# Reordered attention-tail pipeline: early denominators and first normalise, later router loads, and logits moved relative to list products

A Trainium2 kernel in raw Bass, reviewed for correctness before it was run.

## The reference

~~~python
import math
import jax, jax.numpy as jnp
from jax import lax
import numpy as np
D_MODEL = 1024
BATCH = 1
SEQ = 1024
DEPTH = 1
N_MIXERS = 2
N_ATTN_LAYERS = (DEPTH + N_MIXERS - 1) // N_MIXERS
N_CONV_LAYERS = DEPTH // N_MIXERS
HEAD_DIM = 64
N_Q_HEADS = D_MODEL // HEAD_DIM
N_KV_HEADS = 4
GQA_GROUP = N_Q_HEADS // N_KV_HEADS
WINDOW = 128
Q_DIM = N_Q_HEADS * HEAD_DIM
KV_DIM = N_KV_HEADS * HEAD_DIM
QKV_DIM = Q_DIM + 2 * KV_DIM
NUM_BUCKETS = 32
MAX_EXACT = NUM_BUCKETS // 2
MAX_DISTANCE = 128
CONV_CHANNELS = D_MODEL
CONV_WIDTH = 31
N_EXPERTS = 32
TOP_K = 4
D_EXPERT = D_MODEL
SWIGLU_LIMIT = 7.0
SWIGLU_ALPHA = 1.702
EXPERT_BLOCK = 128
NORM_EPS = 1e-5
NEG_INF = -1e30
kernel_name = "hybrid_swa_conformer_moe_adaln"
def _rmsnorm(x, g):
    xf = x.astype(jnp.float32)
    y = xf * lax.rsqrt(jnp.mean(xf * xf, axis=-1, keepdims=True) + NORM_EPS)
    return (y * g.astype(jnp.float32)).astype(x.dtype)
def _layernorm(x, g, b):
    xf = x.astype(jnp.float32)
    mu = jnp.mean(xf, axis=-1, keepdims=True)
    var = jnp.mean(jnp.square(xf - mu), axis=-1, keepdims=True)
    y = (xf - mu) * lax.rsqrt(var + NORM_EPS)
    return (y * g.astype(jnp.float32) + b.astype(jnp.float32)).astype(x.dtype)
def _band_geometry():
    dist = jnp.arange(WINDOW)[:, None] + WINDOW - jnp.arange(2 * WINDOW)[None, :]
    n = jnp.maximum(dist, 0)
    nf = jnp.maximum(n, 1).astype(jnp.float32)
    large = MAX_EXACT + (jnp.log(nf / MAX_EXACT) / math.log(MAX_DISTANCE / MAX_EXACT)
                         * (NUM_BUCKETS - MAX_EXACT)).astype(jnp.int32)
    large = jnp.minimum(large, NUM_BUCKETS - 1)
    bucket = jnp.where(n < MAX_EXACT, n, large)
    return dist, bucket
def _rel_bias(table):
    _, bucket = _band_geometry()
    bias = table[bucket]
    return jnp.transpose(bias, (2, 0, 1)).reshape(N_KV_HEADS, GQA_GROUP, WINDOW, 2 * WINDOW)
def _sliding_window_attention(h, w_qkv, b_qkv, w_o, b_o, sinks, rel_bias):
    bsz, seq, _ = h.shape
    nb = seq // WINDOW
    qkv = h @ w_qkv + b_qkv
    q, k, v = jnp.split(qkv, [Q_DIM, Q_DIM + KV_DIM], axis=-1)
    q = q.reshape(bsz, nb, WINDOW, N_KV_HEADS, GQA_GROUP, HEAD_DIM) * (HEAD_DIM ** -0.5)
    k = k.reshape(bsz, nb, WINDOW, N_KV_HEADS, HEAD_DIM)
    v = v.reshape(bsz, nb, WINDOW, N_KV_HEADS, HEAD_DIM)
    pad = ((0, 0), (1, 0), (0, 0), (0, 0), (0, 0))
    kw = jnp.concatenate([jnp.pad(k, pad)[:, :-1], k], axis=2)
    vw = jnp.concatenate([jnp.pad(v, pad)[:, :-1], v], axis=2)
    scores = jnp.einsum('bnqhgd,bnshd->bnhgqs', q, kw).astype(jnp.float32)
    scores = scores + rel_bias.astype(jnp.float32)[None, None]
    dist, _ = _band_geometry()
    in_window = (dist >= 0) & (dist < WINDOW)
    key_pos = jnp.arange(nb)[:, None] * WINDOW + jnp.arange(2 * WINDOW)[None, :] - WINDOW
    valid = in_window[None] & (key_pos >= 0)[:, None, :]
    scores = jnp.where(valid[None, :, None, None], scores, NEG_INF)
    sink = sinks.astype(jnp.float32).reshape(N_KV_HEADS, GQA_GROUP)[None, None, :, :, None, None]
    sink = jnp.broadcast_to(sink, scores.shape[:-1] + (1,))
    probs = jax.nn.softmax(jnp.concatenate([scores, sink], axis=-1), axis=-1)[..., :-1]
    out = jnp.einsum('bnhgqs,bnshd->bnqhgd', probs.astype(vw.dtype), vw)
    return out.reshape(bsz, seq, Q_DIM) @ w_o + b_o
def _conformer_conv(h, w_in, b_in, w_dw, b_dw, ln_g, ln_b, w_out, b_out):
    u = h @ w_in + b_in
    a, g = jnp.split(u, 2, axis=-1)
    u = a * jax.nn.sigmoid(g)
    y = lax.conv_general_dilated(u, w_dw[:, None, :], window_strides=(1,),
                                 padding=[(CONV_WIDTH - 1, 0)],
                                 dimension_numbers=('NWC', 'WIO', 'NWC'),
                                 feature_group_count=CONV_CHANNELS) + b_dw
    y = jax.nn.silu(_layernorm(y, ln_g, ln_b))
    return y @ w_out + b_out
def _clamped_swiglu(u):
    glu, lin = jnp.split(u, 2, axis=-1)
    glu = jnp.minimum(glu, SWIGLU_LIMIT)
    lin = jnp.clip(lin, -SWIGLU_LIMIT, SWIGLU_LIMIT)
    return glu * jax.nn.sigmoid(SWIGLU_ALPHA * glu) * (lin + 1.0)
def _moe(h, w_r, b_r, w_in, b_in, w_out, b_out):
    bsz, seq, d = h.shape
    n_tok = bsz * seq
    n_slot = n_tok * TOP_K
    hf = h.reshape(n_tok, d)
    logits = hf @ w_r + b_r
    top_val, top_idx = lax.top_k(logits, TOP_K)
    gates = jax.nn.softmax(top_val.astype(jnp.float32), axis=-1).astype(h.dtype)
    flat_e = top_idx.reshape(-1)
    flat_t = jnp.repeat(jnp.arange(n_tok, dtype=jnp.int32), TOP_K)
    flat_g = gates.reshape(-1)
    order = jnp.argsort(flat_e)
    se = flat_e[order]
    counts = jnp.bincount(flat_e, length=N_EXPERTS)
    padded = (counts + EXPERT_BLOCK - 1) // EXPERT_BLOCK * EXPERT_BLOCK
    ustart = jnp.cumsum(counts) - counts
    pend = jnp.cumsum(padded)
    pstart = pend - padded
    dest = pstart[se] + jnp.arange(n_slot) - ustart[se]
    n_pad = n_slot + N_EXPERTS * EXPERT_BLOCK
    n_blk = n_pad // EXPERT_BLOCK
    tok_pad = jnp.zeros((n_pad,), jnp.int32).at[dest].set(flat_t[order])
    g_pad = jnp.zeros((n_pad,), h.dtype).at[dest].set(flat_g[order])
    blk_e = jnp.minimum(jnp.searchsorted(pend, jnp.arange(n_blk) * EXPERT_BLOCK, side='right'),
                        N_EXPERTS - 1)
    xs = hf[tok_pad].reshape(n_blk, EXPERT_BLOCK, d)
    def expert_block(args):
        xb, e = args
        u = xb @ w_in[e] + b_in[e]
        return _clamped_swiglu(u) @ w_out[e] + b_out[e]
    ys = lax.map(expert_block, (xs, blk_e)).reshape(n_pad, d)
    out = jnp.zeros((n_tok, d), h.dtype).at[tok_pad].add(ys * g_pad[:, None])
    return out.reshape(bsz, seq, d)
def setup_inputs(seed: int = 0) -> dict:
    key = jax.random.key(seed)
    ks = jax.random.split(key, 32)
    D, E, F = D_MODEL, N_EXPERTS, D_EXPERT
    nrm = lambda k, shape, s: jax.random.normal(k, shape, jnp.float32) * s
    return {
        "x": nrm(ks[0], (BATCH, SEQ, D), 1.0),
        "c": nrm(ks[1], (BATCH, D), 1.0),
        "w_mod": nrm(ks[2], (DEPTH, D, 6 * D), 0.5 * D ** -0.5),
        "b_mod": nrm(ks[3], (DEPTH, 6 * D), 0.02),
        "norm_mix_g": 1.0 + nrm(ks[4], (DEPTH, D), 0.02),
        "norm_ffn_g": 1.0 + nrm(ks[5], (DEPTH, D), 0.02),
        "attn_w_qkv": nrm(ks[6], (N_ATTN_LAYERS, D, QKV_DIM), D ** -0.5),
        "attn_b_qkv": nrm(ks[7], (N_ATTN_LAYERS, QKV_DIM), 0.02),
        "attn_w_o": nrm(ks[8], (N_ATTN_LAYERS, Q_DIM, D), Q_DIM ** -0.5),
        "attn_b_o": nrm(ks[9], (N_ATTN_LAYERS, D), 0.02),
        "attn_sinks": nrm(ks[10], (N_ATTN_LAYERS, N_Q_HEADS), 0.5),
        "rel_bias_table": nrm(ks[11], (NUM_BUCKETS, N_Q_HEADS), 0.5),
        "conv_w_in": nrm(ks[12], (N_CONV_LAYERS, D, 2 * CONV_CHANNELS), D ** -0.5),
        "conv_b_in": nrm(ks[13], (N_CONV_LAYERS, 2 * CONV_CHANNELS), 0.02),
        "conv_w_dw": nrm(ks[14], (N_CONV_LAYERS, CONV_WIDTH, CONV_CHANNELS), CONV_WIDTH ** -0.5),
        "conv_b_dw": nrm(ks[15], (N_CONV_LAYERS, CONV_CHANNELS), 0.02),
        "conv_ln_g": 1.0 + nrm(ks[16], (N_CONV_LAYERS, CONV_CHANNELS), 0.02),
        "conv_ln_b": nrm(ks[17], (N_CONV_LAYERS, CONV_CHANNELS), 0.02),
        "conv_w_out": nrm(ks[18], (N_CONV_LAYERS, CONV_CHANNELS, D), CONV_CHANNELS ** -0.5),
        "conv_b_out": nrm(ks[19], (N_CONV_LAYERS, D), 0.02),
        "router_w": nrm(ks[20], (DEPTH, D, E), D ** -0.5),
        "router_b": nrm(ks[21], (DEPTH, E), 0.01),
        "moe_w_in": nrm(ks[22], (DEPTH, E, D, 2 * F), D ** -0.5),
        "moe_b_in": nrm(ks[23], (DEPTH, E, 2 * F), 0.02),
        "moe_w_out": nrm(ks[24], (DEPTH, E, F, D), F ** -0.5),
        "moe_b_out": nrm(ks[25], (DEPTH, E, D), 0.02),
        "final_norm_g": 1.0 + nrm(ks[26], (D,), 0.02),
    }
def reference(x, c, w_mod, b_mod, norm_mix_g, norm_ffn_g, attn_w_qkv, attn_b_qkv, attn_w_o, attn_b_o,
              attn_sinks, rel_bias_table, conv_w_in, conv_b_in, conv_w_dw, conv_b_dw, conv_ln_g, conv_ln_b,
              conv_w_out, conv_b_out, router_w, router_b, moe_w_in, moe_b_in, moe_w_out, moe_b_out,
              final_norm_g):
    rel_bias = _rel_bias(rel_bias_table)
    c_act = jax.nn.silu(c)
    for i in range(DEPTH):
        mod = c_act @ w_mod[i] + b_mod[i]
        sh_m, sc_m, g_m, sh_f, sc_f, g_f = jnp.split(mod, 6, axis=-1)
        h = _rmsnorm(x, norm_mix_g[i]) * (1.0 + sc_m[:, None]) + sh_m[:, None]
        j = i // N_MIXERS
        if i % N_MIXERS == 0:
            m = _sliding_window_attention(h, attn_w_qkv[j], attn_b_qkv[j], attn_w_o[j], attn_b_o[j],
                                          attn_sinks[j], rel_bias)
        else:
            m = _conformer_conv(h, conv_w_in[j], conv_b_in[j], conv_w_dw[j], conv_b_dw[j],
                                conv_ln_g[j], conv_ln_b[j], conv_w_out[j], conv_b_out[j])
        x = x + g_m[:, None] * m
        h = _rmsnorm(x, norm_ffn_g[i]) * (1.0 + sc_f[:, None]) + sh_f[:, None]
        x = x + g_f[:, None] * _moe(h, router_w[i], router_b[i], moe_w_in[i], moe_b_in[i],
                                     moe_w_out[i], moe_b_out[i])
    return _rmsnorm(x, final_norm_g)
_drawn_inputs = setup_inputs
def setup_inputs(seed=0):
    import zlib
    import numpy as np
    out = dict(_drawn_inputs(seed))
    spreads = {}
    factors = {'norm_mix_g': 8.0,
     'norm_ffn_g': 3.404,
     'attn_b_qkv': 6.055,
     'attn_b_o': 5.728,
     'attn_sinks': 59.876,
     'router_b': 21.902,
     'moe_b_in': 8.0,
     'moe_b_out': 41.676,
     'final_norm_g': 7.717}
    for name, (base, spread) in spreads.items():
        noise = np.random.default_rng([zlib.crc32(name.encode()), seed]).standard_normal(out[name].shape)
        drawn = base * np.exp(spread * noise) if base else spread * noise
        out[name] = __import__('jax').numpy.asarray(drawn.astype(out[name].dtype))
    for name, factor in factors.items():
        out[name] = (out[name] * factor).astype(out[name].dtype)
    return out
~~~

## The kernel before

This version passed the check below.

Parts that the change does not touch are left out, as marked.

~~~python
import numpy as np
import concourse.bass as bass
from concourse import mybir
from contextlib import ExitStack
P = 128
D = 1024
SEQ = 1024
KT = D // P
TT = SEQ // P
HD = 64
NQ, NKV, GRP = 16, 4, 4
QKV = 1536
NBUCKET = 32
E = 32
TOPK = 4
F = 1024
EPS = 1e-5
NEG = -1e30
UNITS = TT * NKV
RROW = 3 * P
BY_RANK = (192, 184, 176, 176, 168, 168, 160, 152, 152, 152, 144, 144, 128, 128, 128, 128,
           120, 120, 120, 120, 120, 120, 112, 112, 112, 112, 104, 104, 104, 88, 88, 88)
RANKS = tuple(r // 2 if r % 2 == 0 else E - 1 - r // 2 for r in range(E))
WIDTHS = tuple(BY_RANK[k] for k in RANKS)
BASE = tuple(sum(WIDTHS[:r]) for r in range(E))
IDS = max(WIDTHS)
NOVER = (SEQ * TOPK + E * (P - 1)) // P
PIECE = 4096
NPIECE = 6
NRUN = 4
QUERY_HALVES = ((0, 64), (64, P))
NYG = 4
MCOLS = 512
NMOD = 6 * D // MCOLS
V_BMOD, V_GMIX, V_GFFN, V_BQKV, V_BO, V_N = 0, 48, 56, 64, 76, 84
# ... lines 36 to 41 left out
def program(nc, x, c, w_mod, vecs, w_qkv, w_o, sinks, rel_table, router_w, router_b,
# ... lines 43 to 46 left out
    ALU = mybir.AluOpType
    ACT = mybir.ActivationFunctionType
    AX = mybir.AxisListType
    ctx = ExitStack()
    with ctx:
        def sb(name, shape, dt=f32):
            return ctx.enter_context(nc.sbuf_tensor(name, shape, dt))
        def sem(name):
            return ctx.enter_context(nc.semaphore(name))
        bias_rows_d = nc.dram_tensor("bias_rows_d", [NQ, P, RROW], f32).ap()
        xn_d = nc.dram_tensor("xn_d", [SEQ, D], f32).ap()
        list_d = nc.dram_tensor("list_d", [E * SEQ + P, 1], u32).ap()
        acc_d = nc.dram_tensor("acc_d", [SEQ + 2 * P, D], f32).ap()
        gate_d = nc.dram_tensor("gate_d", [SEQ, E], f32).ap()
        yo_d = nc.dram_tensor("yo_d", [NOVER * P, D], f32).ap()
        ring = sb("ring", [P, NPIECE * PIECE])
        xr = sb("xr", [P, TT, D])
        U = sb("U", [P, 18432])
# ... lines 65 to 176 left out
        n_over = vecr[0:1, E:E + 1].bitcast(i32)
        brB = sb("brB", [P, E])
        wr = sb("wr", [P, KT, E])
        places_i = U[:, 15488:15488 + IDS].bitcast(i32)
        zeros_o = xg[:, 0, 0:256].bitcast(u32)
# ... lines 182 to 193 left out
        dest = U[:, 16576:16608].bitcast(u32)
        negm = sb("negm", [P, 2, GRP])
        dsk = sb("dsk", [P, 2, GRP])
        mx = sb("mx", [P, 2, GRP])
        rs = sb("rs", [P, 2, GRP])
        es = sb("es", [P, 2, GRP])
        den = sb("den", [P, 2, GRP])
        rec = sb("rec", [P, 2, GRP])
        ps = ctx.enter_context(nc.psum_tensor("ps", [P, 8 * 512], f32))
        def bank(b, n=1):
            return ps[:, 512 * b:512 * (b + n)]
        s_c = sem("c_loaded"); s_vec = sem("vecs_loaded")
        s_x = [sem(f"x_loaded{t}") for t in range(TT)]
        s_small = sem("bias_inputs_loaded"); s_bv = sem("v_bias_and_sinks_loaded"); s_router = sem("router_loaded")
        s_mod = [sem(f"mod_piece_loaded{b}") for b in range(4)]
        s_msum = sem("mod_summed"); s_modmm = sem("mod_product"); s_modT = sem("modT_ready")
# ... lines 210 to 220 left out
        s_sc = sem("scores_product"); s_sadd = sem("scores_biased"); s_nm = sem("negmax_ready")
        s_exp = sem("exps_ready"); s_nrm = sem("probs_normalised"); s_ptr = sem("probs_transposed")
        s_ptv = sem("probsT_ready"); s_pv = sem("pv_product"); s_km = sem("key_masks_ready")
        s_at = sem("attnT_ready")
        s_rec = sem("denominators_ready"); s_gt = sem("gated_ready"); s_dg = sem("diag_ready"); s_bc = sem("broadcast_product"); s_gB = sem("gates_broadcast"); s_xb = sem("x_plus_bias")
        s_op = sem("o_product"); s_x1 = sem("x1_ready"); s_sq2 = sem("squares2_done"); s_rstd2 = sem("rstd2_ready"); s_xn2 = sem("xn2_ready")
        s_xnd = [sem(f"xn_stored{b}") for b in range(2)]; s_x2 = sem("xn2_transposed"); s_h2a = sem("h2T_ready")
# ... lines 228 to 236 left out
        s_wl = [sem(f"piece_loaded{p}") for p in range(NPIECE)]
        s_idf = sem("lists_ready"); s_idp = sem("ids_product"); s_idx = sem("ids_ready")
        s_g = sem("rows_gathered"); s_xtp = sem("rows_transposed"); s_xT = sem("xT_ready")
        s_mm = sem("step_product"); s_je = sem("up_evacuated"); s_gr = sem("glu_ready"); s_sg = sem("sigmoid_ready")
# ... lines 241 to 255 left out
        NPART = 4
        def x_bank(t, h):
            return (2 * t + h) % 4 if t < 4 else 4 + h
        by_act = [n for n, g in enumerate(groups) if g[0] != "v"]
        by_dve = [n for n, g in enumerate(groups) if g[0] == "v"]
        mod_after = {5: (4,), 6: (5,), 7: (6,), 9: (7,), 11: (8,), 12: (9,), 13: (10,), 14: (11,)}
        gates_after = {15: range(KT), 16: range(KT, 2 * KT)}
        def group_bank(n):
            return bank(n % 4 if n < 16 else 2 + n % 2)
        scores_after = {17: 0, 18: 1}
        def wait_group_evacuated(eng, n):
            if groups[n][0] == "v":
                eng.wait_ge(s_qv, by_dve.index(n) + 1)
            else:
                eng.wait_ge(s_qa, by_act.index(n) + 1)
        def o_start(t):
            return max(2 * KT + 2 * t, 4 * (t + 1) + 1)
        q_late = {n: (n // 2, n % 2) for n in range(2 * KT)}
        o_half = {o_start(t) + h: (t, h) for t in range(TT) for h in range(2)}
        normed = {o_start(t) + 3: t for t in range(TT)}
        x2_half = {o_start(t) + 4 + h: (t, h) for t in range(TT) for h in range(2) if (t, h) != (TT - 1, 1)}
        logit_at = {o_start(t) + 6: t for t in range(TT - 1)}
        choose_at = {o_start(t) + 7: t for t in range(TT)}
        rank_at = {o_start(t) + 7: t for t in range(TT)}
        place_at = {o_start(t) + 8: t for t in range(TT)}
        STEPS = o_start(TT - 1) + 10
        LAST = TT - 1
        def choice_bank(t):
            return bank(0) if t == LAST else bank(3)
        def o_bank(t, h):
            return bank(1) if (t, h) == (LAST, 1) else bank(7 - 2 * h)
        def q_bank(n):
            return bank(7 - 2 * (n % 2))
        def head_at(place):
            return 2 * (place % 2) + place // 2
        def load_piece(eng, e, p, done):
            eng.dma_start(piece(p).rearrange("p (q n) -> p q n", q=NRUN),
                          moe_w[bass.ds(e, 1), p].rearrange("o q p n -> (o p) q n")).then_inc(done, 16)
        def load_runs(eng, e, p, first, end, done):
            eng.dma_start(piece(p).rearrange("p (q n) -> p q n", q=NRUN)[:, first:end, :],
                          moe_w[bass.ds(e, 1), p, first:end].rearrange("o q p n -> (o p) q n")).then_inc(done, 16)
        def loads_of(r, p):
            return (r + 2) * 16 if p == 0 else (r + 1) * 16
        def x_rounds(r):
            return 4 if wide(r) else 2
        def y_rounds(r):
            return [(0, 0), (0, 1), (1, 0), (1, 1)] if wide(r) else [(0, 0), (0, 1)]
        def rows_bank(r, q):
            return (4, 5, 7, 6)[q]
        x_done = [before(r, 2, 4) for r in range(E + 1)]
        y_done = [before(r, 2, 4) for r in range(E + 1)]
# ... lines 307 to 311 left out
        def _(sp):
# ... lines 313 to 349 left out
            for h in range(NQ):
                g, r = h // GRP, h % GRP
                place = g * GRP + (r % 2) * 2 + r // 2
                src = bass.AP(tensor=bias_rows_d.tensor, offset=h * P * RROW + P - 1, ap=[[RROW - 1, P], [1, 2 * P]])
                sp.dma_start(relT[:, place, :], src).then_inc(s_T, 16)
# ... lines 355 to 367 left out
            for t in range(TT - 2):
                store_x1(t)
                store_normed(t)
            sp.wait_ge(s_pv, UNITS)
            sp.wait_ge(s_sadd, UNITS)
            mb_v = moe_b.rearrange("(e i v) p -> v e i p", e=E, v=4)
            for v in range(4):
                sp.dma_start(mb4[v * E:(v + 1) * E, :].rearrange("e (i p) -> e i p", p=P), mb_v[v]).then_inc(s_mb, 16)
            sp.dma_start(fgB, final_g.partition_broadcast(P)).then_inc(s_late, 16)
            sp.dma_start(slots, slot_table.partition_broadcast(P)).then_inc(s_late, 16)
            store_normed(TT - 2)
            store_normed(TT - 1)
# ... lines 380 to 382 left out
            for r in range(E):
                e = sp.value_load(experts[:, r:r + 1], min_val=0, max_val=E - 1)
                for p in range(NPIECE):
                    if r:
                        spread = wide(r) and not wide(r - 1)
                        sp.wait_ge(s_mm, (r - 1) * 16 + (steps_spread if spread else steps_to)[p])
                    if r == 0 and p == 0:
                        load_runs(sp, e, 0, 0, 3, s_wl[0])
                        sp.wait_ge(s_g, gathers[1] * 16)
# ... lines 392 to 557 left out
        def _(act):
# ... lines 559 to 568 left out
            act.wait_ge(s_vT, 1)
            act.activation(vecT[:, :], bank(6)[:, 0:V_N], ACT.Copy).then_inc(s_vecT, 1)
            def squares(t):
                act.wait_ge(s_x[t], 16)
# ... lines 573 to 575 left out
            def tile_copy(t):
                act.wait_ge(s_xt, 2 * t + 1)
                act.activation(hT[:, 0:4, t * P:(t + 1) * P], bank(x_bank(t, 0)).rearrange("p (k n) -> p k n", k=4), ACT.Copy)\
                    .then_inc(s_hta, 1)
            def tile_evacuate(t):
                act.wait_ge(s_xt, 2 * t + 1)
                for k in range(4):
                    last = act.activation(hT[:, k, t * P:(t + 1) * P], bank(x_bank(t, 0))[:, k * P:(k + 1) * P],
                                          ACT.Identity, scale=Am[:, k:k + 1], bias=modT[:, k:k + 1])
                last.then_inc(s_hta, 1)
            for t in range(4):
                squares(t)
            for t in range(4):
                tile_copy(t)
            act.dma_start(bvB[:, :], vecs.rearrange("r n -> (r n)")[(V_BQKV + 10) * P:(V_BQKV + 12) * P]
                           .partition_broadcast(P)).then_inc(s_bv, 16)
            act.dma_start(sinkB[:, :], sinks.partition_broadcast(P)).then_inc(s_bv, 16)
            for t in range(4, TT):
                squares(t)
            act.wait_ge(s_sq, TT)
            def exps(u):
                act.wait_ge(s_nm, u + 1)
                for r in range(GRP):
                    act.activation(scores[:, u % 2, r, P:], scores[:, u % 2, r, P:], ACT.Exp,
                                   bias=negm[:, u % 2, r:r + 1], accum_out=rs[:, u % 2, r:r + 1])
                act.activation(es[:, u % 2, :], dsk[:, u % 2, :], ACT.Exp).then_inc(s_exp, 1)
            for n in by_act:
                kind, m, h = groups[n]
                act.wait_ge(s_qkv, n + 1)
                if kind == "k":
                    for z in range(2):
                        part = slice(64 * z, 64 * z + 64)
                        last = act.activation(kT[part, 2 * m + z, h * 512:h * 512 + 512], group_bank(n)[part, :], ACT.Identity,
                                              bias=vecT[part, V_BQKV + 8 + m:V_BQKV + 9 + m])
                else:
                    if m == 0:
                        act.wait_ge(s_msum, NMOD)
                    last = act.activation(qT[:, 0, m, :], group_bank(n), ACT.Identity, scale=0.125, bias=bq8[:, m:m + 1])
                last.then_inc(s_qa, 1)
                if n == 18:
                    exps(0)
                if n == 0:
                    act.wait_ge(s_coef, 1)
                    tile_evacuate(4)
                elif n == 1:
                    for t in range(5, TT):
                        tile_evacuate(t)
            act.dma_start(brB[:, :], router_b.partition_broadcast(P)).then_inc(s_router, 16)
            act.dma_start(wr[:, :, :], router_w.rearrange("(k p) n -> p k n", p=P)).then_inc(s_router, 16)
            def normalise(u):
                act.wait_ge(s_rec, u + 1)
                for r in range(GRP):
                    last = act.activation(scores[:, u % 2, r, P:], scores[:, u % 2, r, P:], ACT.Copy,
                                          scale=rec[:, u % 2, r:r + 1])
                last.then_inc(s_nrm, 1)
            def attn_evacuate(u):
                b, g = u // NKV, u % NKV
                act.wait_ge(s_pv, u + 1)
                act.activation(attnT[:, 2 * g:2 * g + 2, b * P:(b + 1) * P],
                               bank(6)[:, 0:256].rearrange("p (m n) -> p m n", m=2), ACT.Copy).then_inc(s_at, 1)
            def squares2(t):
                act.wait_ge(s_x1, 2 * t + 2)
                if t:
                    act.wait_ge(s_sq2, t)
                act.activation(junk2, xr[:, t, :], ACT.Square, accum_out=ss[:, TT + t:TT + t + 1]).then_inc(s_sq2, 1)
            def h2_evacuate(t, h):
                act.wait_ge(s_x2, 2 * t + h + 1)
                if t >= 2 and h == 0:
                    act.wait_ge(s_lg, t - 1)
                for k in range(4 * h, 4 * h + 4):
                    last = act.activation(h2T[:, t % 2, k, :], bank(2)[:, (k % 4) * P:(k % 4 + 1) * P], ACT.Identity,
                                          scale=Af[:, k:k + 1], bias=modT[:, 24 + k:25 + k])
                last.then_inc(s_h2a, 1)
            for u in range(STEPS):
                if u < UNITS:
                    normalise(u)
                if 2 <= u <= UNITS + 1:
                    attn_evacuate(u - 2)
                if u + 1 < UNITS:
                    exps(u + 1)
                if u - 1 in q_late:
                    m, z = q_late[u - 1]
                    act.wait_ge(s_qkv, len(groups) + u)
                    act.activation(qT[:, 1, m, z * 256:z * 256 + 256], q_bank(u - 1)[:, 0:256], ACT.Identity, scale=0.125,
                                   bias=bq8[:, m:m + 1])\
                        .then_inc(s_qa, 1)
                if u in normed:
                    squares2(normed[u])
                if u - 1 in x2_half:
                    h2_evacuate(*x2_half[u - 1])
            act.wait_ge(s_lv, 1)
            act.activation(gates[:, :, :], gates[:, :, :], ACT.Exp).then_inc(s_ge, 1)
            def rows_evacuate(r, q):
                act.wait_ge(s_xtp, x_done[r] + q + 1)
                n = WIDTHS[r]
                each = KT // x_rounds(r)
                for k in range(q * each, (q + 1) * each):
                    at = k % each * (512 // each)
                    last = act.activation(xT[:, k, 0:n], bank(rows_bank(r, q))[:, at:at + n], ACT.Identity,
                                          scale=Af[:, k:k + 1], bias=modT[:, 24 + k:25 + k])
                last.then_inc(s_xT, 1)
            def final_squares(t):
# ... lines 678 to 681 left out
            def slot(r):
                n = WIDTHS[r]
                for j in range(8):
                    act.wait_ge(s_gr, r * 8 + j + 1)
                    act.activation(sbuf_[:, j % 2, 0:n], gbuf[:, j % 2, 0:n], ACT.Sigmoid, scale=1.702)\
                        .then_inc(s_sg, 1)
                    if r == E - 1 and j >= 5:
                        final_squares(j - 5)
                if r + 1 < E:
                    for q in range(x_rounds(r + 1)):
                        rows_evacuate(r + 1, q)
                for m in range(8):
                    if r == E - 1 and m < TT - 3:
                        final_squares(m + 3)
                    act.wait_ge(s_mm, r * 16 + 8 + m + 1)
                    act.activation(yT[:, m, 0:n], bank(m % 4)[:, 0:n], ACT.Identity, scale=modT[:, 40 + m:41 + m],
                                   bias=biasT[:, 16 + m, r:r + 1]).then_inc(s_me, 1)
            act.wait_ge(s_lg, TT)
# ... lines 700 to 706 left out
            for h in range(2):
                half = slice(h * 512, h * 512 + 512)
                act.wait_ge(s_ye, y_done[E - 1] + h + 1)
                act.activation(junk5[0:n, half], ysb[0:n, 0, half], ACT.Square, scale=D ** -0.5,
                               accum_out=ss[0:n, 3 * TT + h:3 * TT + h + 1]).then_inc(s_lsq, 1)
            act.wait_ge(s_over, 1)
            n_more = act.value_load(n_over, min_val=0, max_val=NOVER)
            with act.If(n_more >= 1):
                with act.Fori(0, NOVER) as i:
                    with act.If(i < n_more):
                        act.wait_ge(s_ox, i * 1 + 1)
                        for k in range(KT):
                            last = act.activation(xT[:, k, 0:P], bank(4 + k // 4)[:, k % 4 * P:(k % 4 + 1) * P], ACT.Identity,
                                                  scale=Af[:, k:k + 1], bias=modT[:, 24 + k:25 + k])
                        last.then_inc(s_oxT, 1)
                        for j in range(8):
                            act.wait_ge(s_ogr, i * 8 + j + 1)
                            act.activation(sbuf_[:, j % 2, 0:P], gbuf[:, j % 2, 0:P], ACT.Sigmoid, scale=1.702).then_inc(s_osg, 1)
                        for m in range(8):
                            act.wait_ge(s_omm, i * 16 + 8 + m + 1)
                            act.activation(yT[:, m, 0:P], bank(m % 4)[:, 0:P], ACT.Identity, scale=modT[:, 40 + m:41 + m],
                                           bias=bias_now[:, 16 + m:17 + m]).then_inc(s_ome, 1)
                for t in range(TT):
# ... lines 730 to 734 left out
        def _(dve):
# ... lines 736 to 833 left out
            def scores_in(u):
# ... lines 835 to 837 left out
                if u >= 2:
                    dve.wait_ge(s_ptr, u - 1)
                s = scores[:, u % 2, :, z:]
                src = bank(0, 2).rearrange("p (h n) -> p h n", h=GRP)[:, :, z:]
                dve.tensor_tensor(out=s, in0=src, in1=relT[:, g * GRP:(g + 1) * GRP, z:], op=ALU.add).then_inc(s_sadd, 1)
                dve.wait_ge(s_sadd, u + 1)
                wrapped = scores[:, u % 2, :, P:]
                if b:
                    link(dve.tensor_tensor(out=wrapped, in0=wrapped, in1=scores[:, u % 2, :, 0:P], op=ALU.max))
                link(dve.tensor_reduce(out=mx[:, u % 2, :], in_=wrapped, axis=AX.X, op=ALU.max))
                link(dve.scalar_tensor_tensor(out=negm[:, u % 2, :], in0=mx[:, u % 2, :], scalar=-1.0,
                                              in1=nsink[:, g * GRP:(g + 1) * GRP], op0=ALU.mult, op1=ALU.min))
                dve.tensor_tensor(out=dsk[:, u % 2, :], in0=negm[:, u % 2, :], in1=nsink[:, g * GRP:(g + 1) * GRP],
                                  op=ALU.subtract).then_inc(s_nm, 1)
            def probs_out(u):
                dve.wait_ge(s_ptr, u + 1)
                if u >= 2:
                    dve.wait_ge(s_pv, u - 1)
                src = bank(4).rearrange("p (h n) -> p h n", h=GRP)
                for v in range(2 if u // NKV else 1):
                    last = dve.tensor_tensor(out=probsT[:, u % 2, v, :].rearrange("p (h n) -> p h n", h=GRP), in0=src,
                                             in1=key_mask[:, v:v + 1, :].to_broadcast([P, GRP, P]), op=ALU.mult)
                last.then_inc(s_ptv, 1)
            def denominators(u):
                dve.wait_ge(s_exp, u + 1)
                link(dve.tensor_tensor(out=den[:, u % 2, :], in0=rs[:, u % 2, :], in1=es[:, u % 2, :], op=ALU.add))
                dve.reciprocal(rec[:, u % 2, :], den[:, u % 2, :]).then_inc(s_rec, 1)
            def o_gate(t, h):
                cols = slice(h * 512, h * 512 + 512)
                dve.wait_ge(s_op, 2 * t + h + 1)
                if t or h:
                    dve.wait_ge(s_x1, 2 * t + h)
                dve.tensor_tensor(out=gated, in0=o_bank(t, h), in1=gmB[:, cols], op=ALU.mult).then_inc(s_gt, 1)
# ... lines 871 to 882 left out
            def choose(t):
                dve.wait_ge(s_lg, t + 1)
                if t == 0:
                    dve.wait_ge(s_router, 32)
                link(dve.tensor_tensor(out=lg[:, :], in0=choice_bank(t)[:, 0:E], in1=brB[:, :], op=ALU.add))
                link(dve.max(out=top8[:, t, :], in_=lg[:, :]))
                link(dve.max_index(out=idx8[:, :], in_max=top8[:, t, :], in_values=lg[:, :]))
# ... lines 890 to 916 left out
                dve.wait_ge(s_rank, t + 1)
                link(dve.tensor_tensor(out=ohp[:, :, :], in0=onehot,
                                       in1=choice_bank(t)[:, 0:E].rearrange("p (o e) -> p o e", o=1).to_broadcast([P, TOPK, E]),
                                       op=ALU.mult))
                link(dve.tensor_reduce(out=here, in_=ohp[:, :, :], axis=AX.X, op=ALU.add))
                for j in range(TOPK):
                    last = dve.tensor_scalar(at_place[:, j, :], place_row[:, :], here[:, j:j + 1], None, ALU.is_equal)
                last.then_inc(s_dest, 1)
            def add_list(t):
                dve.wait_ge(s_list, t + 1)
                src = bank(3)[:, 288:288 + IDS]
                if t:
                    ins = dve.tensor_tensor(out=ids_f, in0=src, in1=ids_f, op=ALU.add)
                else:
                    ins = dve.tensor_copy(ids_f, src)
                ins.then_inc(s_idf, 1)
                dve.wait_ge(s_idf, t + 1)
            scores_in(0)
            for u in range(STEPS):
                if 1 <= u <= UNITS:
                    probs_out(u - 1)
                if u < UNITS:
                    denominators(u)
                if u + 1 < UNITS:
                    scores_in(u + 1)
                if u - 1 in o_half:
                    o_gate(*o_half[u - 1])
                    residual(*o_half[u - 1])
                if u in place_at:
                    places(place_at[u])
                if u in normed and normed[u] == LAST:
                    link(dve.tensor_scalar(in_group, e_f[:, 0:4], float(E), p_e[:, 0:1], ALU.mult, ALU.add))
                    link(dve.tensor_scalar(in_group, in_group, p_f[:, 0:1], None, ALU.is_equal))
                    choose(choose_at[u])
                if u in normed:
                    norm2(normed[u])
                if u in place_at and place_at[u] == LAST - 1:
                    choose(LAST)
                if u in place_at and place_at[u] < LAST:
                    add_list(place_at[u])
                if u in choose_at:
                    if choose_at[u] < LAST - 1:
                        choose(choose_at[u])
                    count(choose_at[u])
                if u in normed and normed[u] == LAST:
                    last_half()
            dve.wait_ge(s_cnt, 1)
            cnt_row, cnt_col = bank(2)[:, 256:256 + E], bank(2)[0:E, 288:289]
            dve.scalar_tensor_tensor(out=keyrow, in0=cnt_row, scalar=float(E), in1=e_f[:, :], op0=ALU.mult, op1=ALU.subtract)
            link(dve.tensor_scalar(keycol4, bank(2)[:, 288:289], float(E), p_e[:, 0:1], ALU.mult, ALU.subtract))
            link(dve.scalar_tensor_tensor(out=junk4, in0=keyrow, scalar=keycol4, in1=ones[:, 0:E], op0=ALU.is_gt, op1=ALU.mult,
                                          accum_out=rankcol4))
# ... lines 969 to 1048 left out
            def rows_out(r, rounds):
                dve.wait_ge(s_sg_in, gathers[r + 1] * 16)
                for q, (b, h) in enumerate(y_rounds(r)):
                    if q not in rounds:
                        continue
                    rows = blocks(r)[b][1]
# ... lines 1055 to 1058 left out
            def slot(r):
# ... lines 1060 to 1072 left out
                for j in range(9):
                    if j < 8:
                        up(j)
                    if j == 1 and r:
                        rows_gate(r - 1)
                        rows_out(r - 1, range(4))
# ... lines 1079 to 1168 left out
        def _(pe):
# ... lines 1170 to 1182 left out
            def mod_partials(n):
# ... lines 1184 to 1189 left out
                for a in range(2):
                    if n == 3 and a:
                        pe.wait_ge(s_mod3, 16)
                    for g in range(4):
# ... lines 1194 to 1196 left out
            def x_transpose(t):
                pe.wait_ge(s_xn, t + 1)
                if t == 4:
                    pe.wait_ge(s_msum, NPART)
                    pe.wait_ge(s_Rs, 1)
                elif t > 4:
                    pe.wait_ge(s_hta, t)
                    pe.wait_ge(s_htv, t + KT)
                elif t >= 2:
                    pe.wait_ge(s_hta, t - 1)
                    pe.wait_ge(s_htv, t - 1)
# ... lines 1208 to 1228 left out
            def scores_product(u):
                b, g = u // NKV, u % NKV
                if u >= 1:
                    pe.wait_ge(s_sadd, u)
                for place in range(GRP):
                    r = head_at(place)
                    part = slice(64 * (r % 2), 64 * (r % 2) + 64)
# ... lines 1236 to 1272 left out
            def probs_transpose(u):
                pe.wait_ge(s_nrm, u + 1)
                if u >= 1:
                    pe.wait_ge(s_ptv, u)
                for place in range(GRP):
                    last = pe.transpose(bank(4)[:, place * P:(place + 1) * P], scores[:, u % 2, place, P:], ident[:, :])
                last.then_inc(s_ptr, 1)
            def pv_product(u):
# ... lines 1281 to 1293 left out
            def o_product(t, h):
# ... lines 1295 to 1297 left out
                if (t, h) == (LAST, 1):
                    pe.wait_ge(s_sadd, UNITS)
                elif t:
                    pe.wait_ge(s_gt, 2 * t if t == LAST else 2 * t + h - 1)
                else:
# ... lines 1303 to 1305 left out
                                     start=(k == 0), stop=(k == KT - 1))
                last.then_inc(s_op, 1)
            def q_product(m, z):
                if m or z:
                    pe.wait_ge(s_qa, len(by_act) + 2 * m + z - 1)
                for k in range(KT):
                    last = pe.matmul(q_bank(2 * m + z)[:, 0:256], wq[:, k, m * P:(m + 1) * P], hT[:, k, 512 + z * 256:768 + z * 256],
                                     start=(k == 0), stop=(k == KT - 1))
                last.then_inc(s_qkv, 1)
            def xn2_transpose(t, h):
                pe.wait_ge(s_xn2, t + 1)
                if (t or h) and (t, h) != (LAST, 1):
                    pe.wait_ge(s_h2a, 2 * t + h)
                for k in range(4):
                    last = pe.transpose(bank(4 if (t, h) == (LAST, 1) else 2)[:, k * P:(k + 1) * P],
                                        xn2[:, t % 2, (4 * h + k) * P:(4 * h + k + 1) * P], ident[:, :])
                last.then_inc(s_x2, 1)
            def logits(t):
                pe.wait_ge(s_h2a, 2 * t + 2)
                if t == LAST:
                    pe.wait_ge(s_xn2, TT)
                elif t >= 1:
                    pe.wait_ge(s_idf, t)
                else:
                    pe.wait_ge(s_router, 32)
                for k in range(KT):
                    for lo, hi in QUERY_HALVES:
                        last = pe.matmul(bank(0 if t == LAST else 3)[lo:hi, 0:E], h2T[:, t % 2, k, lo:hi], wr[:, k, :],
                                         start=(k == 0), stop=(k == KT - 1))
                last.then_inc(s_lg, 1)
            def ranks(t):
                pe.wait_ge(s_mask, t + 1)
                last = pe.matmul(choice_bank(t)[:, 0:E], tri[:, :], mask[:, t % 2, :], start=True, stop=(t == 0))
                if t:
                    last = pe.matmul(choice_bank(t)[:, 0:E], ones[:, :], macc[:, t - 1, :], start=False, stop=True)
                last.then_inc(s_rank, 1)
            def lists(t):
                pe.wait_ge(s_dest, t + 1)
                for j in range(TOPK):
                    last = pe.matmul(bank(3)[j * E:(j + 1) * E, 288:288 + IDS], token_of[:, j, :], at_place[:, j, :],
                                     start=True, stop=True)
                last.then_inc(s_list, 1)
            def keep_busy(n):
                for _ in range(n):
                    pe.matmul(bank(5), ident[:, :], U[:, 8192:8704], start=True, stop=True)
            busy_logits = {LAST - 1: 1}
            busy_ranks = {LAST - 2: 1, LAST - 1: 2, LAST: 2}
            for u in range(STEPS):
                if u < UNITS:
                    probs_transpose(u)
                if 1 <= u <= UNITS:
                    pv_product(u - 1)
                if u + 2 < UNITS:
                    scores_product(u + 2)
                if u in q_late:
                    q_product(*q_late[u])
                if u in o_half:
                    o_product(*o_half[u])
                if u in x2_half:
                    xn2_transpose(*x2_half[u])
                    if x2_half[u] == (LAST, 0):
                        xn2_transpose(LAST, 1)
                        keep_busy(2)
                        logits(LAST)
                if u in place_at and place_at[u] < TT - 1:
                    lists(place_at[u])
                if u in logit_at:
                    keep_busy(busy_logits.get(logit_at[u], 0))
                    logits(logit_at[u])
                if u in rank_at:
                    keep_busy(busy_ranks.get(rank_at[u], 0))
                    ranks(rank_at[u])
            pe.wait_ge(s_macc, TT)
            pe.matmul(bank(2)[:, 256:256 + E], ones[:, :], macc[:, TT - 1, :], start=True, stop=True)
            for j in range(TOPK):
                last = pe.matmul(bank(2)[j * E:(j + 1) * E, 288:289], macc[:, TT - 1, :], ones[:, 0:1], start=True, stop=True)
            last.then_inc(s_cnt, 1)
            keep_busy(1)
            lists(TT - 1)
            pe.wait_ge(s_perm, 1)
            pe.matmul(bank(2)[0:1, 320:320 + E], p_f[0:E, 0:1], perm, start=True, stop=True).then_inc(s_eid, 1)
            pe.wait_ge(s_idf, TT)
            pe.matmul(bank(6)[:, 0:32], ids_f[:, 0:P], perm4, start=True, stop=True)
            pe.matmul(bank(6)[0:IDS - P, 32:64], ids_f[:, P:IDS], perm4, start=True, stop=True).then_inc(s_idp, 1)
            keep_busy(1)
            pe.wait_ge(s_mb, 64)
            pe.wait_ge(s_perm, 2)
            for i in range(6):
                last = pe.matmul(bank(0, 2)[:, i * P:(i + 1) * P], mb4[:, i * P:(i + 1) * P], perm_diag.rearrange("p v e -> p (v e)"),
                                 start=True, stop=True)
            last.then_inc(s_bt, 1)
# ... lines 1397 to 1419 left out
            def rows_back(r, halves=(0, 1)):
# ... lines 1421 to 1423 left out
                for b, h in y_rounds(r):
                    if h not in halves:
                        continue
                    rows = blocks(r)[b][1]
# ... lines 1428 to 1431 left out
            def slot(r):
                n = WIDTHS[r]
                parts = ((0, P),) if wide(r) else ((0, 64), (64, P))
                def up_product(j, s, k):
                    w = piece(j // 2).rearrange("p (k s n) -> p k s n", k=KT, s=2)
                    for lo, hi in parts:
                        last = pe.matmul(bank(j % 4)[lo:hi, s * 256:s * 256 + n], w[:, k, s, (j % 2) * P + lo:(j % 2) * P + hi],
                                         xT[:, k, 0:n], start=(k == 0), stop=(k == KT - 1))
                    return last
                pe.wait_ge(s_xT, x_done[r + 1])
                for j in range(8):
                    if j % 2 == 0:
                        pe.wait_ge(s_wl[j // 2], loads_of(r, j // 2))
                    if j >= 4:
                        pe.wait_ge(s_je, r * 8 + j - 3)
                    elif r:
                        pe.wait_ge(s_me, r * 8 + j - 3)
                    for s in range(2):
                        for k in range(KT):
                            last = up_product(j, s, k)
                    last.then_inc(s_mm, 1)
                    if j == 0 and r:
                        rows_back(r - 1)
                if r + 1 < E:
                    for q in range(x_rounds(r + 1)):
                        rows_transpose(r + 1, q)
                for m in range(8):
# ... lines 1459 to 1471 left out
                    last.then_inc(s_mm, 1)
                    if r == E - 1 and m == 5:
                        rows_back(r, (0,))
            keep_busy(1)
# ... lines 1476 to 1537 left out
def kernel(x, c, w_mod, b_mod, norm_mix_g, norm_ffn_g, attn_w_qkv, attn_b_qkv, attn_w_o, attn_b_o,
# ... lines 1539 to 1561 left out
    for name, a in ins.items():
        a = np.ascontiguousarray(a)
        arrays[f"in_{name}"] = a
        args.append(nc.dram_tensor(f"in_{name}", a.shape, mybir.dt.from_np(a.dtype), kind="ExternalInput").ap())
    args.append(nc.dram_tensor("out_0", (SEQ + P, D), mybir.dt.float32, kind="ExternalOutput").ap())
# ... lines 1567 to 1570 left out
~~~

## The change

The change shortens stalls in the software pipeline that overlaps windowed attention with the output projection, router logits and list building. On VectorE, the softmax denominators of a unit are computed one step early whenever the rest of the step is filled with normalisation, choice or placement work. On ScalarE, the first normalise moves up directly behind the first exponentials, and the router weight loads are issued at step 4. On TensorE, router logits are issued ahead of the previous tile's list product, and their wait on `s_idf` is derived from how many list products precede them.

~~~diff
--- before.py
+++ after.py
@@ -278,8 +278,11 @@
         choose_at = {o_start(t) + 7: t for t in range(TT)}
         rank_at = {o_start(t) + 7: t for t in range(TT)}
         place_at = {o_start(t) + 8: t for t in range(TT)}
         STEPS = o_start(TT - 1) + 10
+        summed_after = {u + 1: u for u in range(UNITS) if u and (u in choose_at or u in place_at or u in normed)}
+        def lists_before(t):
+            return sum(u < o_start(t) + 6 for u in place_at)
         LAST = TT - 1
         def choice_bank(t):
             return bank(0) if t == LAST else bank(3)
         def o_bank(t, h):
@@ -598,8 +601,14 @@
                 for r in range(GRP):
                     act.activation(scores[:, u % 2, r, P:], scores[:, u % 2, r, P:], ACT.Exp,
                                    bias=negm[:, u % 2, r:r + 1], accum_out=rs[:, u % 2, r:r + 1])
                 act.activation(es[:, u % 2, :], dsk[:, u % 2, :], ACT.Exp).then_inc(s_exp, 1)
+            def normalise(u):
+                act.wait_ge(s_rec, u + 1)
+                for r in range(GRP):
+                    last = act.activation(scores[:, u % 2, r, P:], scores[:, u % 2, r, P:], ACT.Copy,
+                                          scale=rec[:, u % 2, r:r + 1])
+                last.then_inc(s_nrm, 1)
             for n in by_act:
                 kind, m, h = groups[n]
                 act.wait_ge(s_qkv, n + 1)
                 if kind == "k":
@@ -613,22 +622,15 @@
                     last = act.activation(qT[:, 0, m, :], group_bank(n), ACT.Identity, scale=0.125, bias=bq8[:, m:m + 1])
                 last.then_inc(s_qa, 1)
                 if n == 18:
                     exps(0)
+                    normalise(0)
                 if n == 0:
                     act.wait_ge(s_coef, 1)
                     tile_evacuate(4)
                 elif n == 1:
                     for t in range(5, TT):
                         tile_evacuate(t)
-            act.dma_start(brB[:, :], router_b.partition_broadcast(P)).then_inc(s_router, 16)
-            act.dma_start(wr[:, :, :], router_w.rearrange("(k p) n -> p k n", p=P)).then_inc(s_router, 16)
-            def normalise(u):
-                act.wait_ge(s_rec, u + 1)
-                for r in range(GRP):
-                    last = act.activation(scores[:, u % 2, r, P:], scores[:, u % 2, r, P:], ACT.Copy,
-                                          scale=rec[:, u % 2, r:r + 1])
-                last.then_inc(s_nrm, 1)
             def attn_evacuate(u):
                 b, g = u // NKV, u % NKV
                 act.wait_ge(s_pv, u + 1)
                 act.activation(attnT[:, 2 * g:2 * g + 2, b * P:(b + 1) * P],
@@ -646,9 +648,12 @@
                     last = act.activation(h2T[:, t % 2, k, :], bank(2)[:, (k % 4) * P:(k % 4 + 1) * P], ACT.Identity,
                                           scale=Af[:, k:k + 1], bias=modT[:, 24 + k:25 + k])
                 last.then_inc(s_h2a, 1)
             for u in range(STEPS):
-                if u < UNITS:
+                if u == 4:
+                    act.dma_start(brB[:, :], router_b.partition_broadcast(P)).then_inc(s_router, 16)
+                    act.dma_start(wr[:, :, :], router_w.rearrange("(k p) n -> p k n", p=P)).then_inc(s_router, 16)
+                if 1 <= u < UNITS:
                     normalise(u)
                 if 2 <= u <= UNITS + 1:
                     attn_evacuate(u - 2)
                 if u + 1 < UNITS:
@@ -934,17 +939,19 @@
             scores_in(0)
             for u in range(STEPS):
                 if 1 <= u <= UNITS:
                     probs_out(u - 1)
-                if u < UNITS:
+                if u < UNITS and u not in summed_after:
                     denominators(u)
                 if u + 1 < UNITS:
                     scores_in(u + 1)
                 if u - 1 in o_half:
                     o_gate(*o_half[u - 1])
                     residual(*o_half[u - 1])
                 if u in place_at:
                     places(place_at[u])
+                if u + 1 < UNITS and u + 1 in summed_after:
+                    denominators(u + 1)
                 if u in normed and normed[u] == LAST:
                     link(dve.tensor_scalar(in_group, e_f[:, 0:4], float(E), p_e[:, 0:1], ALU.mult, ALU.add))
                     link(dve.tensor_scalar(in_group, in_group, p_f[:, 0:1], None, ALU.is_equal))
                     choose(choose_at[u])
@@ -1323,11 +1330,11 @@
             def logits(t):
                 pe.wait_ge(s_h2a, 2 * t + 2)
                 if t == LAST:
                     pe.wait_ge(s_xn2, TT)
-                elif t >= 1:
-                    pe.wait_ge(s_idf, t)
-                else:
+                elif lists_before(t):
+                    pe.wait_ge(s_idf, lists_before(t))
+                if t == 0:
                     pe.wait_ge(s_router, 32)
                 for k in range(KT):
                     for lo, hi in QUERY_HALVES:
                         last = pe.matmul(bank(0 if t == LAST else 3)[lo:hi, 0:E], h2T[:, t % 2, k, lo:hi], wr[:, k, :],
@@ -1366,13 +1373,13 @@
                     if x2_half[u] == (LAST, 0):
                         xn2_transpose(LAST, 1)
                         keep_busy(2)
                         logits(LAST)
-                if u in place_at and place_at[u] < TT - 1:
-                    lists(place_at[u])
                 if u in logit_at:
                     keep_busy(busy_logits.get(logit_at[u], 0))
                     logits(logit_at[u])
+                if u in place_at and place_at[u] < TT - 1:
+                    lists(place_at[u])
                 if u in rank_at:
                     keep_busy(busy_ranks.get(rank_at[u], 0))
                     ranks(rank_at[u])
             pe.wait_ge(s_macc, TT)
~~~

## The check

The check is the build for the chip, then a run in the instruction-level simulator with its race detector on. The run must end, and the outputs must be finite and agree with the reference within bounds. The ways it can end:

A. it passes
B. a data race: two accesses to the same memory (SBUF, PSUM or DRAM) that nothing orders, a PSUM bank conflict among them
C. a semaphore race: a wait that different increments can meet, or an increment or clear that is not ordered with a wait and can change what the wait sees
D. deadlock or hang: instructions wait on each other for ever, whether the build finds the cycle, the simulator stops, or the run times out
E. NaN or inf turns up in an output or on the way
F. wrong values: finite, but they differ from the reference by more than the check allows
G. a read of memory that was never written or still holds another tile's data, or an access out of bounds
H. the build refuses the kernel: no space, an operand or instruction that the hardware rules do not allow, or a check of the builder such as low-precision accumulation
I. the chip stops the program with an error

## The review, before the run

**Step numbers.** `o_start` gives 16, 18, 20, 22, 24, 26, 29, 33.
- `logit_at` = {22:0, 24:1, 26:2, 28:3, 30:4, 32:5, 35:6}.
- `rank_at` and `choose_at` = {23:0, 25:1, 27:2, 29:3, 31:4, 33:5, 36:6, 40:7}.
- `place_at` = {24:0, 26:1, 28:2, 30:3, 32:4, 34:5, 37:6, 41:7}.

For t = 1..5, `logits(t)` and `lists(t-1)` share a PE step, so the swap matters five times.

**PSUM bank 3, columns 0:32 (least trust).** Writers are `logits(t)` and `ranks(t)`, since `choice_bank(t)` is `bank(3)` for t < 7. Readers are `choose(t)` and `places(t)`. The latter reads `in1=choice_bank(t)[:, 0:E]` after `dve.wait_ge(s_rank, t + 1)`.

Before the change, PE at step 24 ran `lists(0)` first. That starts with `pe.wait_ge(s_dest, t + 1)`, so `places(0)` had finished with the ranks. It was followed by the `s_idf` wait. Now `logits(1)` comes first, and `lists_before(1)` = 0, so no `s_idf` wait is emitted. The only wait left inside it is `pe.wait_ge(s_h2a, 4)`.

Does `s_h2a` ≥ 4 imply that `places(0)` is done?
- It comes from `h2_evacuate(1, 1)` at ACT step 24, behind `exps(25)`.
- `exps(25)` needs `s_nm` ≥ 26, from `scores_in(25)` in DVE step 24.
- In that DVE step, `o_gate(3,1)`, `residual` and `places(0)` all come after `scores_in(25)`. ACT therefore never waits for `places(0)`.

The other visible PE waits through step 24 are:
- `s_nrm` ≥ 25, reaching `denominators(24)` in DVE step 23;
- `s_ptv` ≥ 24, from `probs_out(23)`, first in DVE step 24;
- `s_sadd` ≥ 26, from `scores_in(25)`;
- `s_gt` ≥ 7, from `o_gate(3,0)` in step 23;
- `s_xn2` ≥ 3, from step 23.

All precede `places(0)` on DVE. The moved `denominators(25)` follows `places(0)`, but its `s_rec` is first consumed at ACT step 25, too late.

So the TensorE write of `bank(3)[lo:hi, 0:E]` and the VectorE read of the same words by `places(0)` are unordered. It is also an unordered pair on one PSUM bank, which the Trainium skill's PSUM page says the hardware does not arbitrate.

The pattern repeats for t = 2..5. `lists_before` = 1, 2, 3, 4 only covers `add_list(t-2)`, while `places(t-1)` belongs to the same step. t = 6 is safe: it waits for six lists, and `add_list(5)` follows `places(5)`. LAST uses bank 0.

Simulated time may favour `places`, because PE has an `o_product` ahead of the logits in several of these steps. Values could then come out right, but no semaphore enforces it.

**Bank 3, columns 288:480.** `lists(t-1)` waits for `s_dest`. `add_list(t-1)` precedes `choose(t)` on DVE and waits for `s_list`, and `ranks(t)` waits for `s_mask`. Safe.

**Denominator schedule.** `summed_after` keys are 20, 22, 24..32. Key 32 is filtered by `u + 1 < UNITS`. Units 0..31 each run once and in order, so `s_rec` counts hold. Safe.

**Deadlock.** `denominators(u+1)` in DVE step u needs `exps(u+1)` in ACT step u, which needs `scores_in(u+1)` earlier in the same DVE step. The visible PE dependencies of that ACT work are from step u-1 or earlier. No cycle.

**Double buffers.** `rec` parity is freed by `normalise(u-1)`, which ACT issues before `exps(u+1)`. `rs`, `es`, `negm` and `dsk` keep their order, because `denominators(u)` still precedes `scores_in(u+2)`. Safe.

**Early `normalise(0)`.** It needs `s_rec` ≥ 1. `denominators(0)` is first in DVE step 0 and needs only `exps(0)`. The loop starts at `1 <= u`, so there is no duplicate. Safe.

**Router loads at step 4.** `wr` and `brB` have their own buffers. `logits(0)` and `choose(0)` still wait for `s_router` 32. Safe.

**Shapes and numerics.** Unchanged.

Chances: A 0.10, B 0.82, C 0.01, D 0.02, E 0.01, F 0.03, G 0.005, H 0.005, I 0.00.

Forecast: B.

## The result

The version failed with a data race.

~~~text
PsumBankConflict: PSUM bank conflict (core 0): PE WRITE(ps) and the earlier DVE READ(ps) both use PSUM bank 3, partitions 0-31, and nothing orders them: the earlier instruction is DVE instruction #402 and engine PE is only synchronized with DVE instructions through #399. Two engines may not access one 2048-byte PSUM bank within the same 32-partition quadrant at the same time, reads included and whether or not their bytes overlap (here partitions 0-127 on DVE and 0-63 on PE): the bank is one single-ported RAM per partition and the hardware does not arbitrate. On trn2 the NEFF runs to completion and NRT reports TRAINIUM_NC_ERROR_TYPE_PSUM_COLLISION (NRT_EXEC_COMPLETED_WITH_ERR, code 1004), a colliding read can return corrupted data and a colliding Activation or DVE write is mostly dropped; measured for every pairing of a PE write, an Activation read or write and a DVE read or write in one block, clean across quadrants and across banks. Order the two with a semaphore wait, or put them on different banks. (neuron-cc's scheduler fences such pairs, in a pass concourse does not run; Tile serializes the accesses to each PSUM bank.)
Prior Instruction I-5804 : DVE TensorTensor wait:S[rank_product]>=1 out=[dt.float32@ohp_set:[[128, 128], [1, 128]]] in=[dt.float32@ring_set+23552:[[24576, 128], [1, 128]], dt.float32@ps_set+1536:[[4096, 128], [0, 4], [1, 32]]] op=AluOpType.mult  update:S[dve_chain]++1
Current Instruction I-9902 :  PE Matmult wait:S[h2T_ready]>=4 out=[dt.float32@ps_set+1536:[[4096, 64], [1, 32]]] in=[dt.float32@wr_set:[[256, 128], [1, 32]], dt.float32@U_set+3072:[[18432, 128], [1, 64]]] start_tensor_calc=True stop_tensor_calc=False tile_size=(128, 64) tile_position=(0, 0) 
~~~

## The repair

A later version passed the same check. Against the failing version:

~~~diff
--- before.py
+++ after.py
@@ -276,18 +276,20 @@
         x2_half = {o_start(t) + 4 + h: (t, h) for t in range(TT) for h in range(2) if (t, h) != (TT - 1, 1)}
         logit_at = {o_start(t) + 6: t for t in range(TT - 1)}
         choose_at = {o_start(t) + 7: t for t in range(TT)}
         rank_at = {o_start(t) + 7: t for t in range(TT)}
         place_at = {o_start(t) + 8: t for t in range(TT)}
         STEPS = o_start(TT - 1) + 10
         summed_after = {u + 1: u for u in range(UNITS) if u and (u in choose_at or u in place_at or u in normed)}
         def lists_before(t):
             return sum(u < o_start(t) + 6 for u in place_at)
+        def ranks_before(t):
+            return sum(u < o_start(t) + 6 for u in rank_at)
         LAST = TT - 1
         def choice_bank(t):
             return bank(0) if t == LAST else bank(3)
         def o_bank(t, h):
             return bank(1) if (t, h) == (LAST, 1) else bank(7 - 2 * h)
         def q_bank(n):
             return bank(7 - 2 * (n % 2))
         def head_at(place):
             return 2 * (place % 2) + place // 2
@@ -1327,18 +1329,20 @@
                     last = pe.transpose(bank(4 if (t, h) == (LAST, 1) else 2)[:, k * P:(k + 1) * P],
                                         xn2[:, t % 2, (4 * h + k) * P:(4 * h + k + 1) * P], ident[:, :])
                 last.then_inc(s_x2, 1)
             def logits(t):
                 pe.wait_ge(s_h2a, 2 * t + 2)
                 if t == LAST:
                     pe.wait_ge(s_xn2, TT)
                 elif lists_before(t):
                     pe.wait_ge(s_idf, lists_before(t))
+                if 0 < t < LAST:
+                    pe.wait_ge(s_dest, ranks_before(t))
                 if t == 0:
                     pe.wait_ge(s_router, 32)
                 for k in range(KT):
                     for lo, hi in QUERY_HALVES:
                         last = pe.matmul(bank(0 if t == LAST else 3)[lo:hi, 0:E], h2T[:, t % 2, k, lo:hi], wr[:, k, :],
                                          start=(k == 0), stop=(k == KT - 1))
                 last.then_inc(s_lg, 1)
             def ranks(t):
                 pe.wait_ge(s_mask, t + 1)
~~~

## Which parts matter

Each of these was run through the same check:

- only the part of the repair at lines 285 to 285 (from `LAST = TT - 1`) of the failing version: failed with a data race, as before

## Why

**The fault.** For t = 1 to 5 the change issues `logits(t)` ahead of `lists(t-1)` on TensorE, and it replaces `pe.wait_ge(s_idf, t)` with `pe.wait_ge(s_idf, lists_before(t))`. Together these remove both waits that kept the logits of tile t behind `places(t-1)` on VectorE.

The two share storage. `choice_bank(t)` is `bank(3)` for every tile but the last. `places(t)` reads `choice_bank(t)[:, 0:E]`, and the next tile's logits, unless that tile is the last, write `bank(3)[lo:hi, 0:E]`.

**How it was ordered before.** In the passing version `lists(t-1)` came first in the PE step and began with its wait `pe.wait_ge(s_dest, t + 1)`, which for the argument t-1 asks for `s_dest` ≥ t, the count that the last instruction of `places(t-1)` brings. `logits(t)` then also waited for `s_idf` ≥ t, raised by `add_list(t-1)`, which follows `places(t-1)` on VectorE. The second wait could not survive the swap: `add_list(t-1)` waits for `s_list` from `lists(t-1)`, which now stands behind `logits(t)` on PE. Weakening it was necessary, but the `places` ordering went with it.

**The message.** The PE matmul waits for `S[h2T_ready]>=4`. That is `2 * t + 2` with t = 1, so it is the first matmul of `logits(1)`, on partitions 0 to 63. The DVE instruction waits for `S[rank_product]>=1`, so it is the multiply in `places(0)`. Both operands are at `ps_set+1536`, which is 512 × 3, bank 3 column 0.

`o_start(1)` is 18, so `logits(1)` is at step 24, as is `places(0)`. `lists_before(1)` counts place steps below 24 and gives 0, so no `s_idf` wait is emitted. The `s_h2a` wait leads through ACT step 24 to `exps(25)`, whose `s_nm` comes from the end of `scores_in(25)`. `o_gate`, `residual` and `places(0)` follow that on VectorE.

The tool reports PE synchronised through DVE #399 against the read at #402. That fits if #399 is the `s_nm` instruction, `residual` is one instruction and the multiply is the first instruction of `places`, but the body of `residual` and the start of `places` are left out.

**The repair.** The curing line is `pe.wait_ge(s_dest, ranks_before(t))`, under `if 0 < t < LAST:`. `rank_at` has keys 23, 25, 27, 29, 31, 33, 36, 40, and counting those below `o_start(t) + 6` gives 1 to 6 for t = 1 to 6. The wait therefore requires `places(t-1)` to have finished. It orders the write after the read, so it cures the overlap rather than silencing the check. For t = 6 it adds nothing, since `lists_before(6)` = 6 already covers it.

The run with only the `ranks_before` definition failed as before. The definition merely supplies the count; the wait does the work.

The early denominators, early `normalise(0)` and later router loads have nothing to do with the fault. The repair leaves them all in place, and that version passed.

**Not settled.** By the same counting, t = 2 to 5 have the same gap, but the report shown names only t = 1. Whether the failing version's values would have been right is not shown.

## On a chip

Yes, if the two accesses overlap in time: the Trainium skill's PSUM page says a TensorE write against a VectorE read of one bank and quadrant raises `PSUM_COLLISION` and that colliding readers mostly get wrong data. By the code alone, logits that land before `places` reads would also overwrite the ranks in the same columns. Whether the timing on a chip would produce either is not shown.

## The review in hindsight

The forecast was right, and so was the pair of instructions. The deciding step was the question "Does `s_h2a` ≥ 4 imply that `places(0)` is done?", followed back through `exps(25)` to `scores_in(25)`, which stands ahead of `places(0)` in the same DVE step. Evaluating `lists_before(1)` = 0 showed that the replacement wait vanishes for that tile.

The review also went through other visible PE waits up to step 24 rather than stopping at the first. That closed the chance of an indirect ordering through `s_nrm`, `s_ptv`, `s_sadd`, `s_gt` or `s_xn2`. Its list leaves out `s_mask` ≥ 1, which `ranks(0)` waits for at step 23; that cannot order the pair either, since `places(0)` itself waits for `ranks(0)`. It predicted both the shared words and the bank conflict.

One thing it did not spell out is why the old `s_idf` count had to change: kept as it was, it would have made `logits(t)`, for t = 1 to 5, wait for work behind itself on PE. No real flaw affects the conclusion.

## What to carry to other kernels

When an instruction moves ahead of another on the same engine, list every wait the overtaken instruction performed, because the mover may have been relying on those too. Here `lists` carried the `s_dest` wait that protected a bank `logits` overwrites.

When a wait count is lowered to avoid a cycle, write down each read and write the old count covered and check what orders it now, adding a wait where nothing does. Evaluate the new formula for each trip, especially where it gives zero and the wait disappears.
